# Two-layer gated convolution and chunked sink-attention network with split-precision matmuls

A Trainium2 kernel in raw Bass, and a series of changes to it. Each change is traced through the code, then its result is given.

The weights stream in as 132 units through four slots. The sync engine loads `raw`, the scalar engine rounds it into `w_hi`, the vector engine subtracts to give `w_lo`, and the tensor engine multiplies both parts with the split activations in `x_hl` or `y_hl`. Each of the two layers runs a key/value projection (units 0 and 1 of the layer), four groups of twelve units and sixteen output units. Sums alternate between two accumulators, and the scalar and vector engines bring them out into the shared buffers `buf_a`, `buf_b` and `buf_d`; GPSIMD adds squares and part of the residual. Only counting semaphores order the engines: `hi_ready`, `lo_ready` and `units_done` count units, and some of these counts also guard the reuse of the shared buffers.

## The inputs

The reference program's inputs, by name, type and shape:

~~~text
x: float32 [1, 256, 2048]
norm_g: float32 [2, 2048]
w_in: float32 [2, 2048, 6400]
conv_w: float32 [2, 3, 1024]
sinks: float32 [2, 16]
gn_conv: float32 [2, 1024]
gn_attn: float32 [2, 1024]
w_out: float32 [2, 2048, 2048]
final_g: float32 [2048]
~~~

## The kernel

This version passes the check below. Parts that the changes do not touch are left out, as marked.

~~~python
from contextlib import ExitStack
import concourse.bass as bass
from concourse import mybir
F32 = mybir.dt.float32
F32R = mybir.dt.float32r
ALU = mybir.AluOpType
ACT = mybir.ActivationFunctionType
AX_X = mybir.AxisListType.X
P = 128
D_MODEL, SEQ, DEPTH = 2048, 256, 2
CHUNK, HEAD = 64, 64
CONV_WIDTH = ATTN_WIDTH = D_MODEL // 2
TILES = D_MODEL // P
HALF = TILES // 2
LANES = 2
BLOCK = LANES * P
GROUPS = CONV_WIDTH // BLOCK
GROUP_BLOCKS = 6
GROUP_UNITS = 2 * GROUP_BLOCKS
OUT_BLOCKS = D_MODEL // BLOCK
LAYER_UNITS = 2 * (1 + GROUPS * GROUP_BLOCKS + OUT_BLOCKS)
LAYER_SUMS = 1 + GROUPS * GROUP_BLOCKS + 2 * OUT_BLOCKS
UNITS = DEPTH * LAYER_UNITS
SLOTS = 4
HIGH_AHEAD, LOW_AHEAD = 3, 2
QUARTERS = 4
UNIT_PARTS = (4, 2)
X_PARTS = ((0, 1), (1, 1), (2, 1), (3, 1), (4, 2), (6, 2))
EARLY_SQUARES = (6, 7)
CHUNKS = SEQ // CHUNK
NEG = -1e30
EPS = 1e-5
SCALE = HEAD ** -0.5
SWAP = [*range(8, 16), *range(0, 8), *range(16, 32)]
CONV_TAPS = 3
G_TAP, G_CONV, G_ATTN, G_SINK = 0, 6, 8, 10
GROUP_COLS = 18
NORM_AT = DEPTH * GROUPS * GROUP_COLS
FINAL_AT = NORM_AT + DEPTH * TILES
PARAMS = FINAL_AT + TILES
COS_AT, SIN_AT, IDENT_AT = 0, SEQ, 2 * SEQ
CONSTS = 2 * SEQ + P
def build(nc, x_in, weights, params_in, consts_in, out):
    with ExitStack() as ctx:
        def sb(name, shape, dt=F32):
            return ctx.enter_context(nc.sbuf_tensor(name, shape, dt))
        def ps(name, shape):
            return ctx.enter_context(nc.psum_tensor(name, shape, F32))
        def sem(name):
            return ctx.enter_context(nc.semaphore(name))
# ... lines 51 to 77 left out
        def over_lanes(row):
            return row.unsqueeze(1).to_broadcast([P, LANES, SEQ])
# ... lines 80 to 89 left out
        def group_param(layer, i, at, n):
            return params[:, bass.ds(i * GROUP_COLS + (layer * GROUPS * GROUP_COLS + at), n)]
        q_rows = buf_a[:, :, :].rearrange("p j n -> p (j n)")
        q_by_lane = q_rows.rearrange("p (c j n) -> p j c n", c=CHUNKS, j=LANES)
        def by_lane(buf):
            return buf[:, :, :].rearrange("p j (c n) -> p j c n", c=CHUNKS)
        def chunks(ap):
            return ap.rearrange("p (c n) -> p c n", c=CHUNKS)
# ... lines 98 to 137 left out
        x_plus_attn, x_new, x_gained, x_final = (
            sem("x_plus_attn"), sem("x_new"), sem("x_gained"), sem("x_final"))
        def unit_of_group(layer):
            return LAYER_UNITS * layer + 2
        def unit_of_out(layer):
            return LAYER_UNITS * layer + 2 + GROUPS * GROUP_UNITS
        def sum_of_group(layer):
            return LAYER_SUMS * layer + 1
        def sum_of_out(layer):
            return LAYER_SUMS * layer + 1 + GROUPS * GROUP_BLOCKS
        def slot_of(at):
            return at % SLOTS
        def freed(step, at, i):
            return i * step + (at + 3)
        def x_landed_for(t):
            return x_landed[[n for n, (first, pairs) in enumerate(X_PARTS) if first <= t < first + pairs][0]]
        def load_x(engine, n):
            tiles = slice(2 * X_PARTS[n][0], 2 * sum(X_PARTS[n]))
            engine.dma_start(x[:, tiles, :], x_in[:, tiles, :]).then_inc(x_landed[n], 16)
        block = ctx.enter_context(nc.Block())
        @block.sync
        def _(sp):
            def load_part(n, q):
                rows = HALF // UNIT_PARTS[n]
                sp.dma_start(raw[n][:, q * rows:(q + 1) * rows, :], weights[n, :, q * rows:(q + 1) * rows, :],
                             ).then_inc(part_landed[n][q], 16)
# ... lines 164 to 172 left out
            load_part(1, 1)
            sp.dma_start(raw[2][:, :, :], weights[2]).then_inc(raw_landed[2], 16)
            sp.dma_start(consts[:, :], consts_in).then_inc(consts_landed, 16)
            sp.dma_start(raw[3][:, :, :], weights[3]).then_inc(raw_landed[3], 16)
            with sp.Fori(1, UNITS // SLOTS) as g:
                for s in range(SLOTS):
                    sp.wait_ge(lo_ready, g * SLOTS + (s + 1 - SLOTS))
                    sp.dma_start(raw[s][:, :, :],
                                 weights[bass.ds(g * SLOTS + s, 1)].rearrange("u p k n -> p (u k) n"),
                                 ).then_inc(raw_landed[s], 16)
            for b in range(OUT_BLOCKS):
                sp.wait_ge(x_final, b + 1)
                sp.dma_start(out[:, 2 * b:2 * b + 2, :], x[:, 2 * b:2 * b + 2, :]).then_inc(out_stored, 16)
            sp.wait_ge(out_stored, 16 * OUT_BLOCKS)
        @block.tensor
        def _(pe):
            def unit(step, at, i, sum_step, sum_at, moving, tile, first=True, last=True, before=None):
                pair, slot = sum_at % 2, slot_of(at)
                if first:
                    pe.wait_ge(acc_free, i * sum_step + (sum_at + 1))
                if at >= 2:
                    pe.wait_ge(hi_ready, i * step + (at + 1))
                    pe.wait_ge(lo_ready, i * step + (at + 1))
                for k in range(HALF):
                    if before:
                        before(k)
                    for lane in range(LANES):
                        cols = slice(lane * P, lane * P + P)
                        pe.matmul(acc[pair][:, lane, :], w_hi[slot][:, k, cols],
                                  moving[:, tile + k, :, :], start=first and k == 0, stop=False)
                        mm = pe.matmul(acc[pair][:, lane, SEQ:], w_lo[slot][:, k, cols],
                                       moving[:, tile + k, 0, :], start=False,
                                       stop=last and k == HALF - 1)
                mm.then_inc(units_done, 1)
            def scores_of_group(layer, kv):
                pe.wait_ge(k_ready, 4 * (layer + 1))
                for c in range(CHUNKS):
                    keys = slice(max(0, c - 1) * CHUNK, (c + 1) * CHUNK)
                    for r in range(2):
                        rows = slice(r * HEAD, r * HEAD + HEAD)
                        mm = pe.matmul(scores[:, r, c * P + (0 if c else CHUNK):(c + 1) * P],
                                       q_rows[rows, c * P:(c + 1) * P], k_dup[rows, kv, keys],
                                       start=True, stop=True)
                mm.then_inc(scores_ready, 1)
            def turn_probs(r, it2):
                pe.wait_ge(probs_ready, it2)
                for c in range(CHUNKS):
                    mm = pe.transpose(turned[:, c * P:(c + 1) * P], probs[r][:, c, :], ident)
                mm.then_inc(probs_turned, 1)
            def values(layer, kv, it2):
                pe.wait_ge(v_ready, layer + 1)
                pe.wait_ge(probs_back, it2)
                for c in range(CHUNKS):
                    for r in range(2):
                        mm = pe.matmul(attn2[r * HEAD:(r + 1) * HEAD, :, c * CHUNK:(c + 1) * CHUNK],
                                       v_band[:, c, kv * HEAD:(kv + 1) * HEAD], probs[r][:, c, :],
                                       start=True, stop=True)
                mm.then_inc(attn_ready, 1)
            def mean(where, sums, start=True, stop=True):
                for lane in range(LANES):
                    mm = pe.matmul(where, mean_mat[:, :], sums[:, lane, :], start=start and lane == 0,
                                   stop=stop and lane == LANES - 1)
                return mm
            pe.wait_ge(mean_set, 1)
            for layer in range(DEPTH):
                for half in range(2):
                    def before_kv(k):
                        if k % 2 == 0:
                            pair, q = half * HALF // 2 + k // 2, k // 2
                            pe.wait_ge(x_low, OUT_BLOCKS * layer + pair + 1)
                            if layer == 0 and q < QUARTERS - 1:
                                pe.wait_ge(quarter_low, (QUARTERS - 1) * half + q + 1)
                            elif layer == 0:
                                pe.wait_ge(lo_ready, half + 1)
                    unit(0, LAYER_UNITS * layer + half, 0, 0, LAYER_SUMS * layer, x_hl, half * HALF,
                         half == 0, half == 1, before_kv)
                def group_unit(i, s, before=None):
                    unit(GROUP_UNITS, unit_of_group(layer) + s, i, GROUP_BLOCKS,
                         sum_of_group(layer) + s // 2, x_hl, s % 2 * HALF, s % 2 == 0, s % 2 == 1, before)
                def mean_of_x(k):
                    if k == (1 if layer == 0 else 0):
                        pe.wait_ge(x_summed, OUT_BLOCKS * (layer + 1))
                        mean(turned[:, 0:SEQ], sum_ax).then_inc(x_mean, 1)
                for s in range(2):
                    group_unit(0, s, mean_of_x if s == (1 if layer == 0 else 0) else None)
                pe.wait_ge(consts_landed, 16)
                pe.wait_ge(x_root, layer + 1)
                pe.wait_ge(v_scaled, layer + 1)
                for c in range(CHUNKS):
                    mm = pe.transpose(turned[:, c * P:(c + 1) * P], v_pad[:, c * CHUNK:c * CHUNK + P], ident)
                mm.then_inc(v_turned, 1)
                def group(i, kv, units):
                    it = i + (layer * GROUPS + 1)
                    it2 = i * 2 + (layer * GROUPS * 2 + 1)
                    for s in units:
                        group_unit(i, s)
                        if s == 3:
                            pe.wait_ge(q_ready, it)
                            scores_of_group(layer, kv)
                        if s == 5:
                            turn_probs(0, it2)
                        if s == 6:
                            pe.wait_ge(probs_back, it2)
                            turn_probs(1, it2 + 1)
                        if s == 7:
                            values(layer, kv, it2 + 1)
# ... lines 279 to 281 left out
                group(GROUPS - 1, 1, range(2, GROUP_UNITS))
                pe.wait_ge(attn_summed, GROUPS * (layer + 1))
                pe.wait_ge(conv_summed, GROUPS * (layer + 1))
                mean(turned[:, 0:SEQ], sum_ax)
                mean(turned[:, SEQ:2 * SEQ], sum_c).then_inc(means_ready, 1)
                def out_units(i, at):
                    def before_conv(k):
                        if k == HALF - LANES:
                            pe.wait_ge(conv_split, GROUPS * (layer + 1))
                    for s in range(4):
                        pe.wait_ge(*((conv_split, GROUPS * (layer + 1) - 1) if s % 2 else
                                     (attn_split, GROUPS * (layer + 1))))
                        unit(4, unit_of_out(layer) + at * 4 + s, i, 4, sum_of_out(layer) + at * 4 + s,
                             y_hl, s % 2 * HALF, before=before_conv if s % 2 else None)
                with pe.Fori(0, OUT_BLOCKS // 2) as i:
                    out_units(i, 0)
            pe.wait_ge(x_summed, OUT_BLOCKS * (DEPTH + 1) - 1)
            mean(turned[:, 0:SEQ], sum_ax, stop=False)
            pe.wait_ge(last_squared, 1)
            mean(turned[:, 0:SEQ], buf_c, start=False).then_inc(x_mean, 1)
        @block.scalar
        def _(act):
            load_x(act, 0)
            act.dma_start(params[:, :], params_in).then_inc(params_landed, 16)
            load_x(act, 1)
            def high(step, at, i):
                slot = slot_of(at)
                if at >= SLOTS:
                    act.wait_ge(units_done, i * step + (at + 1 - SLOTS))
                act.wait_ge(raw_landed[slot], i * (16 * step // SLOTS) + 16 * (at // SLOTS + 1))
                act.activation(w_hi[slot][:, :, :], raw[slot][:, :, :], ACT.Copy).then_inc(hi_ready, 1)
            def copy_low(dst, units, sum_at):
                act.wait_ge(units_done, units)
                act.activation(dst[:, :, :], acc[sum_at % 2][:, :, SEQ:], ACT.Copy).then_inc(low_copied, 1)
            def high_x(tile, gain_at):
                for lane in range(LANES):
                    a = act.activation(x_hl[:, bass.ds(tile + lane, 1), 0, :], x[:, bass.ds(tile + lane, 1), :],
                                       ACT.Copy, scale=params[:, bass.ds(tile + (gain_at + lane), 1)])
                a.then_inc(x_high, 1)
            def root(n):
                act.wait_ge(x_mean, n)
                act.activation(rs_x[:, :], turned[:, 0:SEQ], ACT.Sqrt, bias=eps,
                               scale=CONV_WIDTH / D_MODEL).then_inc(x_root, 1)
            for t in range(TILES // 2):
                n, q = t // QUARTERS, t % QUARTERS
                act.wait_ge(part_landed[n][q * UNIT_PARTS[n] // QUARTERS], 16)
                act.activation(w_hi[n][:, 2 * q:2 * q + 2, :], raw[n][:, 2 * q:2 * q + 2, :], ACT.Copy,
                               ).then_inc(quarter_high if q < QUARTERS - 1 else hi_ready, 1)
                if t == 0:
                    act.wait_ge(params_landed, 16)
                act.wait_ge(x_landed_for(t), 16)
                high_x(2 * t, NORM_AT)
            for n in range(2, HIGH_AHEAD + 1):
                high(0, n, 0)
            for t, dst in zip(EARLY_SQUARES, (buf_a, buf_b)):
                act.activation(dst[:, :, :], x[:, 2 * t:2 * t + 2, :], ACT.Square).then_inc(early_squared, 1)
            act.wait_ge(eps_set, 1)
            for layer in range(DEPTH):
                base, first_sum = LAYER_UNITS * layer, LAYER_SUMS * layer
                if layer:
                    high(0, base + HIGH_AHEAD, 0)
                high(0, base + 1 + HIGH_AHEAD, 0)
                if layer == 0:
                    act.wait_ge(x_summed, OUT_BLOCKS)
                copy_low(buf_a, base + 2, first_sum)
                root(layer + 1)
# ... lines 348 to 350 left out
                act.activation(v_band[:, :, :].rearrange("p c n -> p (c n)"), turned[:, :],
                               ACT.Copy).then_inc(v_ready, 1)
                def group(i, steps):
                    it = i + (layer * GROUPS + 1)
                    it2 = i * 2 + (layer * GROUPS * 2 + 1)
                    def copy(dst, j):
                        copy_low(dst, i * GROUP_UNITS + (unit_of_group(layer) + 2 * j + 2),
                                 sum_of_group(layer) + j)
                    def wait_scaled(j):
                        act.wait_ge(scaled, i * GROUP_BLOCKS + (sum_of_group(layer) + j + 1))
                    for s in steps:
                        if s == 2:
                            act.wait_ge(lo_ready, i * GROUP_UNITS + (unit_of_group(layer) + LOW_AHEAD + 1))
                            copy(buf_a, 0)
                        if s == 4:
                            copy(buf_d, 1)
                        if s == 6:
                            act.wait_ge(scores_ready, it)
                            copy(buf_a, 2)
                        if s == 8:
                            copy(buf_b, 3)
                        if s == 10:
                            act.wait_ge(attn_split, it)
                            copy(buf_a, 4)
                        if s == 12:
                            act.wait_ge(attn_squared, it)
                            copy(buf_b, 5)
                        if s == 6 or s == 7:
                            act.wait_ge(probs_turned, it2 + (s - 6))
                            act.activation(probs[s - 6][:, :, :], chunks(turned[:, :]),
                                           ACT.Copy).then_inc(probs_back, 1)
                        if s == 9:
                            act.wait_ge(attn_gated, it2 + 1)
                            act.activation(y_hl[:, bass.ds(i * 2, 2), 0, :], buf_a[:, :, :],
                                           ACT.Copy).then_inc(attn_high, 1)
                        if s < 12 or len(steps) == GROUP_UNITS:
                            high(GROUP_UNITS, unit_of_group(layer) + s + HIGH_AHEAD, i)
                        if s == 4:
                            wait_scaled(1)
                            act.activation(buf_d[:, :, :], buf_d[:, :, :], ACT.Silu).then_inc(attn_gate, 1)
                            act.wait_ge(sink_less, it)
                            act.activation(sink_exp, sink_exp, ACT.Exp).then_inc(sink_ready, 1)
                            for r in range(2):
                                for c in range(CHUNKS):
                                    n = r * CHUNKS + c
                                    a = act.activation(
                                        probs[r][:, c, :], scores[:, r, c * P:(c + 1) * P], ACT.Exp,
                                        bias=neg_max[:, n:n + 1], scale=SCALE,
                                        accum_out=row_sum[:, n:n + 1])
                            a.then_inc(exp_ready, 1)
                        if s == 8:
                            act.wait_ge(attn_ready, it)
                            act.wait_ge(cu_ready, it)
                            act.activation(buf_b[:, :, :], attn2, ACT.Copy).then_inc(attn_copied, 1)
                        if s == 12:
                            wait_scaled(5)
                            act.activation(buf_b[:, :, :], buf_b[:, :, :], ACT.Silu).then_inc(conv_gate, 1)
                            act.wait_ge(conv_gated, it2 + 1)
                            act.activation(y_hl[:, bass.ds(i * 2 + HALF, 2), 0, :], buf_a[:, :, :],
                                           ACT.Copy).then_inc(conv_high, 1)
                with act.Fori(0, GROUPS - 1) as i:
                    group(i, range(2, GROUP_UNITS + 2))
# ... lines 413 to 417 left out
                def update_x(i, b):
                    if last_layer:
                        if isinstance(i, int) and b == 1:
                            act.wait_ge(x_new, OUT_BLOCKS * DEPTH)
                            act.activation(buf_c[:, :, :], x[:, TILES - 2:TILES, :],
                                           ACT.Square).then_inc(last_squared, 1)
                            act.wait_ge(last_squared, 1)
                        else:
                            act.wait_ge(x_squared, i * 2 + (EARLY_SQUARES[0] + OUT_BLOCKS * layer + b + 1))
                        for lane in range(LANES):
                            t = 2 * b + lane
# ... lines 429 to 431 left out
                    else:
                        act.wait_ge(x_new, i * 2 + (OUT_BLOCKS * layer + b + 1))
                        high_x(i * 4 + 2 * b, NORM_AT + TILES * (layer + 1))
                high(0, unit_of_out(layer) + HIGH_AHEAD, 0)
                act.wait_ge(conv_split, GROUPS * (layer + 1))
                def out_steps(i, steps):
                    for s in steps:
                        copy_low(buf_a if s % 2 else buf_b, i * 4 + (unit_of_out(layer) + s),
                                 sum_of_out(layer) + s - 1)
                        n = unit_of_out(layer) + s + HIGH_AHEAD
                        if not isinstance(i, int) or (s < 4 and n + 4 * i < UNITS):
                            high(4, n, i)
                        if s % 2 == 0:
                            update_x(i, s // 2 - 1)
# ... lines 446 to 450 left out
        def _(dve):
            def low(step, at, i):
                slot = slot_of(at)
                if at >= SLOTS:
                    dve.wait_ge(units_done, i * step + (at + 1 - SLOTS))
                dve.wait_ge(hi_ready, i * step + (at + 1))
                dve.tensor_tensor(w_lo[slot][:, :, :], raw[slot][:, :, :], w_hi[slot][:, :, :].bitcast(F32),
                                  ALU.subtract).then_inc(lo_ready, 1)
            def low_x(tile, gain_at):
                for lane in range(LANES):
                    v = dve.scalar_tensor_tensor(
                        out=x_hl[:, bass.ds(tile + lane, 1), 1, :], in0=x[:, bass.ds(tile + lane, 1), :],
                        scalar=params[:, bass.ds(tile + (gain_at + lane), 1)],
                        in1=x_hl[:, bass.ds(tile + lane, 1), 0, :].bitcast(F32),
                        op0=ALU.mult, op1=ALU.subtract)
                v.then_inc(x_low, 1)
            def low_y(tile):
                return dve.tensor_tensor(y_hl[:, bass.ds(tile, 2), 1, :], buf_a[:, :, :],
                                         y_hl[:, bass.ds(tile, 2), 0, :].bitcast(F32), ALU.subtract)
            def leave_psum(dst, step, at, i):
                dve.wait_ge(low_copied, i * step + (at + 1))
                dve.tensor_tensor(dst[:, :, :], acc[at % 2][:, :, 0:SEQ], dst[:, :, :],
                                  ALU.add).then_inc(acc_free, 1)
            def factor(dst, step, at, i, rs, then_wait=True):
                dve.wait_ge(acc_free, freed(step, at, i))
                dve.tensor_tensor(dst[:, :, :], dst[:, :, :], rs, ALU.mult).then_inc(scaled, 1)
                if then_wait:
                    dve.wait_ge(scaled, i * step + (at + 1))
            dve.memset(mean_mat[:, :], 1.0 / CONV_WIDTH).then_inc(mean_set, 1)
            dve.memset(eps, EPS).then_inc(eps_set, 1)
            for r in range(2):
                dve.memset(scores[:, r, 0:CHUNK], NEG).then_inc(acc_free, 1)
            dve.memset(conv_in[:, :, 0:CONV_TAPS - 1], 0.0).then_inc(pads_set, 1)
            dve.wait_ge(params_landed, 16)
            for t in range(TILES // 2):
                n, q = t // QUARTERS, t % QUARTERS
                if q < QUARTERS - 1:
                    dve.wait_ge(quarter_high, (QUARTERS - 1) * n + q + 1)
                else:
                    dve.wait_ge(hi_ready, n + 1)
                part = slice(2 * q, 2 * q + 2)
                dve.tensor_tensor(w_lo[n][:, part, :], raw[n][:, part, :], w_hi[n][:, part, :].bitcast(F32),
                                  ALU.subtract).then_inc(quarter_low if q < QUARTERS - 1 else lo_ready, 1)
                dve.wait_ge(x_high, t + 1)
                low_x(2 * t, NORM_AT)
            dve.wait_ge(consts_landed, 16)
            dve.wait_ge(pads_set, 1)
            def factor_of_x(n):
                dve.wait_ge(x_root, n)
                dve.reciprocal(rs_x[:, :], rs_x[:, :]).then_inc(x_rs, 1)
                dve.wait_ge(x_rs, n)
            for layer in range(DEPTH):
                base, kv_sum = LAYER_UNITS * layer, LAYER_SUMS * layer
                low(0, base + LOW_AHEAD, 0)
                low(0, base + 1 + LOW_AHEAD, 0)
                dve.memset(v_pad[:, 0:CHUNK], 0.0).then_inc(v_padded, 1)
                leave_psum(buf_a, 0, kv_sum, 0)
                factor_of_x(layer + 1)
                dve.wait_ge(v_padded, layer + 1)
                dve.wait_ge(acc_free, freed(0, kv_sum, 0))
                dve.tensor_tensor(v_pad[:, CHUNK:CHUNK + SEQ], buf_a[:, 1, :], rs_x[:, :],
                                  ALU.mult).then_inc(v_scaled, 1)
                dve.tensor_tensor(buf_a[:, 0, :], buf_a[:, 0, :], rs_x[:, :], ALU.mult).then_inc(scaled, 1)
                dve.wait_ge(scaled, kv_sum + 1)
                dve.wait_ge(v_scaled, layer + 1)
                dve.stream_shuffle(buf_b[:, 0, :], buf_a[:, 0, :], SWAP).then_inc(k_swapped, 1)
                dve.tensor_tensor(buf_a[:, 1, :], buf_a[:, 0, :], consts[:, COS_AT:COS_AT + SEQ],
                                  ALU.mult).then_inc(k_cos, 1)
                dve.wait_ge(k_swapped, layer + 1)
                dve.tensor_tensor(buf_b[:, 1, :], buf_b[:, 0, :], consts[:, SIN_AT:SIN_AT + SEQ],
                                  ALU.mult).then_inc(k_sin, 1)
                dve.wait_ge(k_cos, layer + 1)
                dve.wait_ge(k_sin, layer + 1)
                for j in range(LANES):
                    src = slice(j * HEAD, (j + 1) * HEAD)
                    for r in range(2):
                        dve.tensor_tensor(k_dup[r * HEAD:(r + 1) * HEAD, j, :], buf_a[src, 1, :],
                                          buf_b[src, 1, :], ALU.add).then_inc(k_ready, 1)
                dve.wait_ge(k_ready, 4 * (layer + 1))
                with dve.Fori(0, GROUPS) as i:
                    it = i + (layer * GROUPS + 1)
                    it2 = i * 2 + (layer * GROUPS * 2 + 1)
                    def leave(dst, j):
                        leave_psum(dst, GROUP_BLOCKS, sum_of_group(layer) + j, i)
                    def times_rs(dst, j, then_wait=True):
                        factor(dst, GROUP_BLOCKS, sum_of_group(layer) + j, i, rs_x2, then_wait)
                    for s in range(GROUP_UNITS):
                        if s == 2:
                            leave(buf_a, 0)
                            times_rs(buf_a, 0)
                            dve.wait_ge(v_turned, layer + 1)
                            dve.tensor_tensor(buf_c[:, :, :], buf_a[:, :, :], cos2, ALU.mult).then_inc(q_cos, 1)
                            dve.stream_shuffle(buf_b[:, :, :], buf_a[:, :, :], SWAP).then_inc(q_swapped, 1)
                            dve.wait_ge(q_swapped, it)
                            dve.tensor_tensor(buf_b[:, :, :], buf_b[:, :, :], sin2, ALU.mult).then_inc(q_sin, 1)
                            dve.wait_ge(q_cos, it)
                            dve.wait_ge(q_sin, it)
                            dve.tensor_tensor(q_by_lane, by_lane(buf_c), by_lane(buf_b),
                                              ALU.add).then_inc(q_ready, 1)
# ... lines 550 to 555 left out
                        if s == 8:
                            leave(buf_b, 3)
                            times_rs(buf_b, 3)
                            dve.tensor_tensor(conv_in[:, :, CONV_TAPS - 1:], buf_a[:, :, :], buf_b[:, :, :],
                                              ALU.mult).then_inc(cu_ready, 1)
                            dve.wait_ge(cu_ready, it)
                            for tap, done in enumerate((tap0, tap1, tap2)):
                                for lane in range(LANES):
                                    src = conv_in[:, lane, tap:tap + SEQ]
                                    w = group_param(layer, i, G_TAP + tap * LANES + lane, 1)
                                    if tap == 0:
                                        dve.tensor_scalar(buf_c[:, lane, :], src, w, None,
                                                          ALU.mult).then_inc(done, 1)
                                    else:
                                        dve.wait_ge((tap0, tap1)[tap - 1], it2 + lane)
                                        dve.scalar_tensor_tensor(
                                            out=buf_c[:, lane, :], in0=src, scalar=w, in1=buf_c[:, lane, :],
                                            op0=ALU.mult, op1=ALU.add).then_inc(done, 1)
                        if s == 9:
                            dve.wait_ge(attn_copied, it)
                            for lane in range(LANES):
                                dve.scalar_tensor_tensor(
                                    out=buf_a[:, lane, :], in0=buf_b[:, lane, :],
                                    scalar=group_param(layer, i, G_ATTN + lane, 1), in1=buf_d[:, lane, :],
                                    op0=ALU.mult, op1=ALU.mult).then_inc(attn_gated, 1)
                            dve.wait_ge(attn_high, it)
                            low_y(i * 2).then_inc(attn_split, 1)
                        if s == 10:
                            leave(buf_a, 4)
                            times_rs(buf_a, 4)
                            dve.wait_ge(tap2, it2 + 1)
                            dve.tensor_tensor(buf_d[:, :, :], buf_a[:, :, :], buf_c[:, :, :],
                                              ALU.mult).then_inc(conv_ready, 1)
                        if s == 5:
                            dve.wait_ge(exp_ready, it)
                            dve.tensor_tensor(inv_den, row_sum, sink_exp, ALU.add).then_inc(den_ready, 1)
                            dve.wait_ge(den_ready, it)
                            dve.reciprocal(inv_den, inv_den).then_inc(inv_ready, 1)
                            dve.wait_ge(inv_ready, it)
                            for r in range(2):
                                by = inv_den[:, CHUNKS * r:CHUNKS * (r + 1)].unsqueeze(2).to_broadcast(
                                    [P, CHUNKS, P])
                                dve.tensor_tensor(probs[r][:, :, :], probs[r][:, :, :], by,
                                                  ALU.mult).then_inc(probs_ready, 1)
                        low(GROUP_UNITS, unit_of_group(layer) + s + LOW_AHEAD, i)
                        if s == 4:
                            dve.wait_ge(scores_ready, it)
                            sink = group_param(layer, i, G_SINK, 8)
                            for r in range(2):
                                dve.tensor_reduce(row_max[:, CHUNKS * r:CHUNKS * (r + 1)],
                                                  chunks(scores[:, r, :]), AX_X, ALU.max).then_inc(max_ready, 1)
                            dve.wait_ge(max_ready, it2 + 1)
                            dve.scalar_tensor_tensor(out=bound, in0=row_max, scalar=SCALE, in1=sink,
                                                     op0=ALU.mult, op1=ALU.max).then_inc(bounded, 1)
                            dve.wait_ge(bounded, it)
                            dve.tensor_scalar(neg_max, bound, -1.0, None, ALU.mult).then_inc(negated, 1)
                            dve.tensor_tensor(sink_exp, sink, bound, ALU.subtract).then_inc(sink_less, 1)
                    leave(buf_b, 5)
                    times_rs(buf_b, 5, False)
                    dve.wait_ge(conv_squared, it)
                    dve.wait_ge(conv_gate, it)
                    for lane in range(LANES):
                        dve.scalar_tensor_tensor(
                            out=buf_a[:, lane, :], in0=buf_d[:, lane, :],
                            scalar=group_param(layer, i, G_CONV + lane, 1), in1=buf_b[:, lane, :],
                            op0=ALU.mult, op1=ALU.mult).then_inc(conv_gated, 1)
                    dve.wait_ge(conv_high, it)
                    low_y(i * 2 + HALF).then_inc(conv_split, 1)
                low(0, unit_of_out(layer) + LOW_AHEAD, 0)
                leave_psum(buf_a, 0, sum_of_out(layer), 0)
                dve.wait_ge(roots_ready, layer + 1)
                dve.reciprocal(rs_ac[:, :, :], rs_ac[:, :, :]).then_inc(rs_ready, 1)
                dve.wait_ge(rs_ready, layer + 1)
                last_layer = layer == DEPTH - 1
                def out_steps(i, steps):
                    for s in steps:
                        at = sum_of_out(layer) + s - 1
                        dst = buf_a if s % 2 else buf_b
                        if s != 1:
                            leave_psum(dst, 4, at, i)
                        factor(dst, 4, at, i, rs_a2 if s % 2 else rs_c2, s % 2 == 0)
                        b = s // 2 - 1
                        done = i * 2 + (OUT_BLOCKS * layer + b + 1)
                        if s % 2 == 0:
                            tiles = x[:, bass.ds(i * 4 + 2 * b, 2), :]
                            dve.wait_ge(x_plus_attn, done)
                            dve.tensor_tensor(tiles, tiles, buf_b[:, :, :], ALU.add).then_inc(x_new, 1)
                        n = unit_of_out(layer) + s + LOW_AHEAD
                        if not isinstance(i, int) or (s < 4 and n + 4 * i < UNITS):
                            low(4, n, i)
                        if s % 2 == 0 and not last_layer:
                            dve.wait_ge(x_new, done)
                            dve.wait_ge(x_high, done + OUT_BLOCKS)
                            low_x(i * 4 + 2 * b, NORM_AT + TILES * (layer + 1))
                        if s == 4 and not isinstance(i, int):
# ... lines 651 to 655 left out
            for b in range(OUT_BLOCKS):
                dve.wait_ge(x_gained, b + 1)
                dve.tensor_tensor(x[:, 2 * b:2 * b + 2, :], x[:, 2 * b:2 * b + 2, :], rs_x2,
                                  ALU.mult).then_inc(x_final, 1)
        @block.gpsimd
        def _(pool):
            def add_square(src, sums, squared, squares, summed, adds):
                pool.tensor_tensor(square[:, :, :], src, src, ALU.mult).then_inc(squared, 1)
                pool.wait_ge(squared, squares)
                pool.tensor_tensor(sums[:, :, :], sums[:, :, :], square[:, :, :], ALU.add).then_inc(summed, 1)
                pool.wait_ge(summed, adds)
# ... lines 667 to 673 left out
            for n, src in enumerate((buf_a, buf_b)):
                pool.wait_ge(early_squared, n + 1)
                pool.tensor_tensor(sum_ax[:, :, :], sum_ax[:, :, :], src[:, :, :], ALU.add).then_inc(x_summed, 1)
                pool.wait_ge(x_summed, EARLY_SQUARES[n] + 1)
            for layer in range(DEPTH):
                pool.wait_ge(x_mean, layer + 1)
# ... lines 680 to 683 left out
                with pool.Fori(0, GROUPS) as i:
                    it = i + (layer * GROUPS + 1)
                    pool.wait_ge(attn_copied, it)
                    add_square(buf_b[:, :, :], sum_ax, attn_squared, it, attn_summed, it)
                    pool.wait_ge(conv_ready, it)
                    add_square(buf_d[:, :, :], sum_c, conv_squared, it, conv_summed, it)
                pool.wait_ge(means_ready, layer + 1)
# ... lines 691 to 693 left out
                def add_attn(i):
                    pool.wait_ge(scaled, i * 2 + (sum_of_out(layer) + 1))
                    tiles = x[:, bass.ds(i * 2, 2), :]
                    pool.tensor_tensor(tiles, tiles, buf_a[:, :, :], ALU.add).then_inc(x_plus_attn, 1)
                def out_block(i):
                    add_attn(i)
                    pool.wait_ge(x_new, i + (OUT_BLOCKS * layer + 1))
                    block_of_x = x[:, :, :].rearrange("p (b j) n -> p b (j n)", j=LANES)
                    add_square(block_of_x[:, bass.ds(i, 1), :], sum_ax,
                               x_squared, i + (EARLY_SQUARES[0] + OUT_BLOCKS * layer + 1),
                               x_summed, i + (OUT_BLOCKS * (layer + 1) + 1))
# ... lines 705 to 710 left out
def kernel(x, norm_g, w_in, conv_w, sinks, gn_conv, gn_attn, w_out, final_g):
# ... lines 712 to 740 left out
    def by_tile(a):
        return a.reshape(-1, P).T
# ... lines 743 to 776 left out
    args = [nc.dram_tensor("in_" + name, a.shape, mybir.dt.from_np(a.dtype), kind="ExternalInput").ap()
            for name, a in arrays.items()]
    out = nc.dram_tensor("out_t", (P, TILES, SEQ), F32, kind="ExternalOutput").ap()
# ... lines 780 to 783 left out
~~~

## The check

Each version is built for the chip and then run in the instruction-level simulator with its race detector on. The run must end, and the outputs must be finite and agree with the reference within bounds. A version can fail by a data race (a PSUM bank conflict among them), a semaphore race, a deadlock, NaN or inf, wrong values, a read of memory that it has not written, or a refusal by the build. The simulator fills memory that was never written with NaN and refuses most reads of bytes that still belong to an earlier tile.

## Change 1, to the kernel above

~~~diff
--- before.py
+++ after.py
@@ -360,7 +360,7 @@
                         act.wait_ge(scaled, i * GROUP_BLOCKS + (sum_of_group(layer) + j + 1))
                     for s in steps:
                         if s == 2:
-                            act.wait_ge(lo_ready, i * GROUP_UNITS + (unit_of_group(layer) + LOW_AHEAD + 1))
+                            act.wait_ge(lo_ready, i * GROUP_UNITS + (unit_of_group(layer) + LOW_AHEAD + 2))
                             copy(buf_a, 0)
                         if s == 4:
                             copy(buf_d, 1)
~~~

The change raises by one the `lo_ready` count that the scalar engine awaits at step 2 of a group, before `copy(buf_a, 0)`. Two things are to be checked: whether the vector engine can reach the higher count without needing anything the scalar engine does after this wait, and whether that count places the write of `buf_a` after every earlier access to it.

In layer 0 the new count for group i is 12i + 6, supplied by the `low` of unit 12i + 5 at step 1 of the vector loop. That call awaits `units_done` at 12i + 2, less than the 12i + 4 that `copy(buf_a, 0)` needs anyway, and `hi_ready` at 12i + 6. For later groups the scalar engine rounds that unit at step 12 of the group before. For i = 0 its loop opens at step 2 with unit 7; `hi_ready` rises once per unit, so units 5 and 6 are rounded ahead of the loop. The count can be reached.

The calls for units 4 and 5 both follow `dve.wait_ge(k_ready, 4 * (layer + 1))`, whose four additions are the last key reads of `buf_a`. In later groups they follow `low_y(i * 2 + HALF)` in a queue that the Trainium skill's page "PSUM — Partial Sum Buffer" calls strict FIFO. The tensor engine's reads of `q_rows` ended before `scores_ready`, awaited at step 6 of that earlier group. The write comes after every access.

Verdict: it passes the check.

Result: the version passed the check.

## Change 2, to the kernel above

~~~diff
--- before.py
+++ after.py
@@ -331,8 +331,10 @@
                     act.wait_ge(params_landed, 16)
                 act.wait_ge(x_landed_for(t), 16)
                 high_x(2 * t, NORM_AT)
-            for n in range(2, HIGH_AHEAD + 1):
-                high(0, n, 0)
+            act.wait_ge(raw_landed[2], 16)
+            for rows, done in ((slice(0, HALF // 2), quarter_high), (slice(HALF // 2, HALF), hi_ready)):
+                act.activation(w_hi[2][:, rows, :], raw[2][:, rows, :], ACT.Copy).then_inc(done, 1)
+            high(0, 3, 0)
             for t, dst in zip(EARLY_SQUARES, (buf_a, buf_b)):
                 act.activation(dst[:, :, :], x[:, 2 * t:2 * t + 2, :], ACT.Square).then_inc(early_squared, 1)
             act.wait_ge(eps_set, 1)
~~~

The change splits the scalar engine's rounding of unit 2 into two row halves, the first counted on `quarter_high` and the second on `hi_ready`, and leaves unit 3 whole. Two things are to be checked: whether `hi_ready` at 3 tells its waiters that both halves of `w_hi[2]` are written, and whether every wait on `quarter_high` still stands for the quarter it names.

The two slices are rows 0 to 3 and rows 4 to 7, all eight rows of `w_hi[2]`. The opening loop leaves `hi_ready` at 2, the second half makes it 3 and `high(0, 3, 0)` makes it 4. The Trainium skill's page "PSUM — Partial Sum Buffer" gives the scalar engine a strict FIFO queue and fires an engine's increment on completion. The second half stands behind the first, so 3 tells `low(0, base + LOW_AHEAD, 0)` and the tensor engine's unit 2 that both are written. `act.wait_ge(raw_landed[2], 16)` precedes both reads of `raw[2]`, whose refill awaits `lo_ready` at 3, counted by the `low` that first awaited `hi_ready` at 3.

The opening loop raises `quarter_high` three times for each of two units, to 6, and the new half makes 7. The only printed waits are `dve.wait_ge(quarter_high, (QUARTERS - 1) * n + q + 1)`, for 1 to 6. The seventh increment follows those six in the same queue, so each count still names its quarter, and an unawaited 7 holds nothing up.

Verdict: it passes the check.

Result: the version passed the check.

## Change 3, on top of change 2

~~~diff
--- before.py
+++ after.py
@@ -190,7 +190,7 @@
                 pair, slot = sum_at % 2, slot_of(at)
                 if first:
                     pe.wait_ge(acc_free, i * sum_step + (sum_at + 1))
-                if at >= 2:
+                if at > 2:
                     pe.wait_ge(hi_ready, i * step + (at + 1))
                     pe.wait_ge(lo_ready, i * step + (at + 1))
                 for k in range(HALF):
@@ -253,8 +253,14 @@
                     if k == (1 if layer == 0 else 0):
                         pe.wait_ge(x_summed, OUT_BLOCKS * (layer + 1))
                         mean(turned[:, 0:SEQ], sum_ax).then_inc(x_mean, 1)
-                for s in range(2):
-                    group_unit(0, s, mean_of_x if s == (1 if layer == 0 else 0) else None)
+                def halves_of_weights(k):
+                    if k == 0:
+                        pe.wait_ge(quarter_low, 2 * (QUARTERS - 1) + 1)
+                    if k == HALF // 2:
+                        pe.wait_ge(lo_ready, 3)
+                for s, before in enumerate((halves_of_weights, mean_of_x) if layer == 0 else
+                                           (mean_of_x, None)):
+                    group_unit(0, s, before)
                 pe.wait_ge(consts_landed, 16)
                 pe.wait_ge(x_root, layer + 1)
                 pe.wait_ge(v_scaled, layer + 1)
@@ -495,6 +501,12 @@
                                   ALU.subtract).then_inc(quarter_low if q < QUARTERS - 1 else lo_ready, 1)
                 dve.wait_ge(x_high, t + 1)
                 low_x(2 * t, NORM_AT)
+            for rows, above, count, done in (
+                    (slice(0, HALF // 2), quarter_high, 2 * (QUARTERS - 1) + 1, quarter_low),
+                    (slice(HALF // 2, HALF), hi_ready, 3, lo_ready)):
+                dve.wait_ge(above, count)
+                dve.tensor_tensor(w_lo[2][:, rows, :], raw[2][:, rows, :], w_hi[2][:, rows, :].bitcast(F32),
+                                  ALU.subtract).then_inc(done, 1)
             dve.wait_ge(consts_landed, 16)
             dve.wait_ge(pads_set, 1)
             def factor_of_x(n):
@@ -503,10 +515,12 @@
                 dve.wait_ge(x_rs, n)
             for layer in range(DEPTH):
                 base, kv_sum = LAYER_UNITS * layer, LAYER_SUMS * layer
-                low(0, base + LOW_AHEAD, 0)
+                if layer:
+                    low(0, base + LOW_AHEAD, 0)
                 low(0, base + 1 + LOW_AHEAD, 0)
                 dve.memset(v_pad[:, 0:CHUNK], 0.0).then_inc(v_padded, 1)
                 leave_psum(buf_a, 0, kv_sum, 0)
+                low(0, unit_of_group(layer) + LOW_AHEAD, 0)
                 factor_of_x(layer + 1)
                 dve.wait_ge(v_padded, layer + 1)
                 dve.wait_ge(acc_free, freed(0, kv_sum, 0))
@@ -529,14 +543,15 @@
                         dve.tensor_tensor(k_dup[r * HEAD:(r + 1) * HEAD, j, :], buf_a[src, 1, :],
                                           buf_b[src, 1, :], ALU.add).then_inc(k_ready, 1)
                 dve.wait_ge(k_ready, 4 * (layer + 1))
-                with dve.Fori(0, GROUPS) as i:
+                low(0, unit_of_group(layer) + 1 + LOW_AHEAD, 0)
+                def group(i, steps):
                     it = i + (layer * GROUPS + 1)
                     it2 = i * 2 + (layer * GROUPS * 2 + 1)
                     def leave(dst, j):
                         leave_psum(dst, GROUP_BLOCKS, sum_of_group(layer) + j, i)
                     def times_rs(dst, j, then_wait=True):
                         factor(dst, GROUP_BLOCKS, sum_of_group(layer) + j, i, rs_x2, then_wait)
-                    for s in range(GROUP_UNITS):
+                    for s in steps:
                         if s == 2:
                             leave(buf_a, 0)
                             times_rs(buf_a, 0)
@@ -599,6 +614,18 @@
                                     [P, CHUNKS, P])
                                 dve.tensor_tensor(probs[r][:, :, :], probs[r][:, :, :], by,
                                                   ALU.mult).then_inc(probs_ready, 1)
+                        if s == 12:
+                            leave(buf_b, 5)
+                            times_rs(buf_b, 5, False)
+                            dve.wait_ge(conv_squared, it)
+                            dve.wait_ge(conv_gate, it)
+                            for lane in range(LANES):
+                                dve.scalar_tensor_tensor(
+                                    out=buf_a[:, lane, :], in0=buf_d[:, lane, :],
+                                    scalar=group_param(layer, i, G_CONV + lane, 1), in1=buf_b[:, lane, :],
+                                    op0=ALU.mult, op1=ALU.mult).then_inc(conv_gated, 1)
+                            dve.wait_ge(conv_high, it)
+                            low_y(i * 2 + HALF).then_inc(conv_split, 1)
                         low(GROUP_UNITS, unit_of_group(layer) + s + LOW_AHEAD, i)
                         if s == 4:
                             dve.wait_ge(scores_ready, it)
@@ -612,18 +639,9 @@
                             dve.wait_ge(bounded, it)
                             dve.tensor_scalar(neg_max, bound, -1.0, None, ALU.mult).then_inc(negated, 1)
                             dve.tensor_tensor(sink_exp, sink, bound, ALU.subtract).then_inc(sink_less, 1)
-                    leave(buf_b, 5)
-                    times_rs(buf_b, 5, False)
-                    dve.wait_ge(conv_squared, it)
-                    dve.wait_ge(conv_gate, it)
-                    for lane in range(LANES):
-                        dve.scalar_tensor_tensor(
-                            out=buf_a[:, lane, :], in0=buf_d[:, lane, :],
-                            scalar=group_param(layer, i, G_CONV + lane, 1), in1=buf_b[:, lane, :],
-                            op0=ALU.mult, op1=ALU.mult).then_inc(conv_gated, 1)
-                    dve.wait_ge(conv_high, it)
-                    low_y(i * 2 + HALF).then_inc(conv_split, 1)
-                low(0, unit_of_out(layer) + LOW_AHEAD, 0)
+                with dve.Fori(0, GROUPS - 1) as i:
+                    group(i, range(2, GROUP_UNITS + 2))
+                group(GROUPS - 1, range(2, GROUP_UNITS + 1))
                 leave_psum(buf_a, 0, sum_of_out(layer), 0)
                 dve.wait_ge(roots_ready, layer + 1)
                 dve.reciprocal(rs_ac[:, :, :], rs_ac[:, :, :]).then_inc(rs_ready, 1)
~~~

The change splits unit 2's low part into halves that the tensor engine awaits separately, and moves the vector engine's first two `low` calls of each layer's groups ahead of a rotated loop. Two things are to be checked: whether unit 2's matmuls follow the writes of `w_hi[2]` and `w_lo[2]`, and whether the scalar engine's `lo_ready` wait before `copy(buf_a, 0)` still follows the vector engine's last use of `buf_a`.

Unit 2 is exempt under `if at > 2:` and runs with `halves_of_weights`. At k = 0 it awaits `quarter_low` at 7: six from the opening loop and one from the first half, which itself awaited `quarter_high` at 7. The version it starts from reaches that count with rows 0 to 3 of `w_hi[2]`. At k = 4 it awaits `lo_ready` at 3, counted by the second half after `hi_ready` at 3. The matmuls follow the writes.

The next increments of `lo_ready` are unit 3, making 4, and `low(0, unit_of_group(layer) + LOW_AHEAD, 0)`, unit 4, making 5. That call now stands before `factor_of_x`; the first call behind the `k_ready` wait is that of unit 5, making 6.

The scalar engine still awaits 5 before `copy(buf_a, 0)`. Its `units_done` at 4 needs no unit past 3, and the value transposes await nothing from the vector engine beyond `v_scaled`, issued ahead of the multiply counted on `k_cos`. That multiply reads `buf_a[:, 0, :]`, and the copy may overwrite it with no order between them.

Verdict: it fails with a data race.

Result: the version failed with a data race.

~~~text
RaceCondition: Single-core race (core 0)
WRITE(buf_a) without proper synchronization with prior op READ(buf_a) which is DVE instruction #40, but this WRITE is only synchronized with DVE instructions through #37.
Prior Instruction I-4339 : DVE TensorTensor out=[dt.float32@buf_a_set+256:[[512, 128], [1, 256]]] in=[dt.float32@buf_a_set:[[512, 128], [1, 256]], dt.float32@consts_set:[[640, 128], [1, 256]]] op=AluOpType.mult  update:S[k_cos]++1
Current Instruction I-3531 : ACT Activation wait:S[units_done]>=R[Activation_tmp_3528] out=[dt.float32@buf_a_set:[[512, 128], [1, 512]]] in=[dt.float32@acc1_set+256:[[1024, 128], [512, 2], [1, 256]], 0, 1, 0] func=ActivationFunctionType.Copy  update:S[low_copied]++1
~~~

## Change 4, to the kernel above

~~~diff
--- before.py
+++ after.py
@@ -483,6 +483,8 @@
             dve.memset(conv_in[:, :, 0:CONV_TAPS - 1], 0.0).then_inc(pads_set, 1)
             dve.wait_ge(params_landed, 16)
             for t in range(TILES // 2):
+                dve.wait_ge(x_high, t + 1)
+                low_x(2 * t, NORM_AT)
                 n, q = t // QUARTERS, t % QUARTERS
                 if q < QUARTERS - 1:
                     dve.wait_ge(quarter_high, (QUARTERS - 1) * n + q + 1)
@@ -491,8 +493,6 @@
                 part = slice(2 * q, 2 * q + 2)
                 dve.tensor_tensor(w_lo[n][:, part, :], raw[n][:, part, :], w_hi[n][:, part, :].bitcast(F32),
                                   ALU.subtract).then_inc(quarter_low if q < QUARTERS - 1 else lo_ready, 1)
-                dve.wait_ge(x_high, t + 1)
-                low_x(2 * t, NORM_AT)
             dve.wait_ge(consts_landed, 16)
             dve.wait_ge(pads_set, 1)
             def factor_of_x(n):
@@ -503,6 +503,8 @@
                 base, kv_sum = LAYER_UNITS * layer, LAYER_SUMS * layer
                 low(0, base + LOW_AHEAD, 0)
                 low(0, base + 1 + LOW_AHEAD, 0)
+                if layer == 0:
+                    dve.wait_ge(x_summed, OUT_BLOCKS)
                 dve.memset(v_pad[:, 0:CHUNK], 0.0).then_inc(v_padded, 1)
                 leave_psum(buf_a, 0, kv_sum, 0)
                 factor_of_x(layer + 1)
~~~

The change puts `low_x` ahead of the quarter subtraction in the vector engine's opening loop and adds a layer-0 wait for `x_summed` before the `v_pad` memset. Two things are to be checked: whether `x_summed` can reach `OUT_BLOCKS` without anything the vector engine does after that wait, and whether the tensor engine's `x_low` and `quarter_low` waits still cover every operand its first units read.

GPSIMD raises `x_summed` to 7 and 8 by adding `buf_a` and `buf_b` after `early_squared`, and the scalar engine issues those squares before its first `units_done` wait. The scalar engine itself stops at `act.wait_ge(x_summed, OUT_BLOCKS)` before the `copy_low` into `buf_a` whose `low_copied` the vector engine's `leave_psum` awaits. The vector engine thus already needed `x_summed` at 8 just after the memset. The new wait holds back only the `v_pad` memset, whose `v_padded` only the vector engine awaits in the printed lines. Both `low` calls stand ahead of it. The count arrives.

The scalar loop waits for nothing from the vector engine, so `x_high` at t + 1 comes whichever order is used. `low_x` for t still counts `x_low` to t + 1 after `x_high`, and each quarter still counts `quarter_low` or `lo_ready` once, after `quarter_high` or `hi_ready`. For every even k, `before_kv` awaits `x_low` for the pair and the count for quarter k // 2. That covers tiles 2·pair and 2·pair + 1 and weight rows k and k + 1.

Verdict: it passes the check.

Result: the version passed the check.
